# Two-layer modulated transformer with neighbourhood, latent and sliding-window attention and gated FFNs

A Trainium2 kernel in Tile, and a series of changes to it. Each change is traced through the code, then its result is given.

The kernel carries 512 latent and 256 context tokens as eight feature tiles of 128 partitions and applies modulated norms, attention and a gated feed-forward block per layer. Most matrix products run on `PE` as three passes over a high part and a remainder of each operand, gather in PSUM banks of 512 words, and are drained by `V` and `S`. Weights pass through the `wr`, `wh` and `wl` tags, operands through `b` and `st`, and temporaries through `p`; each tag has a fixed number of slots. Most modulation vectors come from the generator `all_mods`, which `bg` and `mod` advance between other work, while `side_work` generators run beside attention. The framework orders reads and writes of each tile and frees its slot after its last access, and `behind` adds scheduling edges that carry no data.

## The inputs

The reference program's inputs, by name, type and shape:

~~~text
x: float32 [1, 512, 1024]
c: float32 [1, 1024]
ctx: float32 [1, 256, 1024]
c_ctx: float32 [1024]
mod_w: float32 [2, 1024, 6144]
mod_b: float32 [2, 6144]
even_w_in: float32 [1, 1024, 1952]
mla_q_norm: float32 [1, 256]
mla_kv_norm: float32 [1, 128]
mla_w_q_up: float32 [1, 256, 768]
mla_w_uk: float32 [1, 8, 128, 64]
mla_w_uv: float32 [1, 8, 128, 64]
na_rel_bias: float32 [1, 8, 15, 31]
even_w_out: float32 [1, 1024, 1024]
odd_w_in: float32 [1, 1024, 1280]
swa_sinks: float32 [1, 16]
odd_w_out: float32 [1, 1024, 1024]
ffn_w_gate_up: float32 [2, 1024, 5632]
ffn_w_down: float32 [2, 2816, 1024]
final_norm: float32 [1024]
~~~

## The kernel

This version passes the check below. Parts that the changes do not touch are left out, as marked.

~~~python
from collections import deque
from contextlib import ExitStack, contextmanager
import numpy as np
import concourse.bass as bass
from concourse import mybir
from concourse._compat import with_exitstack
F32 = mybir.dt.float32
F32R = mybir.dt.float32r
AF = mybir.ActivationFunctionType
ALU = mybir.AluOpType
P = 128
D = 1024
KT = D // P
NL = 512
NX = 256
NT = NL + NX
GW = 64
NBLK = 4
EPS = 1e-6
BIG = -1e30
NFF = 22
DIRECT = (2, 3)
FIRST_STEPS = (5, 10), (6, 12)
CHUNKS = ((0, 4), (4, 4), (8, 4), (12, 4), (16, 3), (19, 3)), ((0, 3), (3, 3), (6, 4), (10, 4), (14, 4), (18, 4))
MLA_SCALE = 96.0 ** -0.5
LOWEST = -3.0e38
LATS = slice(0, NL)
CTXS = slice(NL, NT)
HT = NT // 2
TOK1, TOK2 = slice(0, HT), slice(HT, NT)
BUFS = dict(b=24, part=4, st=12, wr=3, wh=3, wl=3, p=8, ph=4, pl=4, sm=10, nb=2)
SIZES = dict(b=3072, st=3072, p=3072, nb=3072, wr=4096, wh=4096, wl=4096, ph=2048, pl=2048, sm=96)
PBUFS = dict(s=3, t=2, o=1, d=2)
LAG = 1
EV = "dr"
QF = 0
LQ, EACH = 50, 0
NR = "nb"
PE_MODS = ((0, 1), (0, 0), (0, 4), (0, 5))
KEEP = 1
OUTQ = 1
E1, EF = 1, 1
ORDER = ("2", "n3", "m", "")
AFTER = "012k5678"
DBG = 0.38
KC = (0, 1, 0)
VP = 0
TURN1, MANY = (0,), 0
RK, RQ, RL, SQ = (2, 0), (0, 0), (0, 0), 1
PT = (("p", "p", "p", "wr"), ("p", "p", "p", "wr"), ("p",))
COPY = ("vva", "vvva", "vva")
L3 = 50
SCHED = dict(schedule_with_timeline_sim=True)
TURN = ("ttd", "ttd", "td")
LOWER = 150
LOE = {(0, 2, 0): None, (0, 2, 1): None, (0, 5, 0): None, (0, 5, 1): 1, (1, 2, 0): None, (1, 2, 1): None, (1, 5, 0): None, (1, 5, 1): None}
PATTERN = ("fbsfbsfbbsfs",) * 3
BG = ((0, 0, 0, 0, 0), (2, 3), (0, 0), (0, 0))
FIRST = 2000
STEPS = ((2, 3, 4, 4), 5, 3)
HALVES = (slice(0, 256), slice(256, 512))
SWAP8 = [(i // 16) * 16 + (i % 16 + 8) % 16 for i in range(32)]
SWAP16 = [(i + 16) % 32 for i in range(32)]
HB = 8
NEAR = (((0, 0, 256), (256, NL, NX)), ((256, 128, 192), (448, 64, 64), (0, NL, NX)),
        ((256, 256, 192), (448, 192, 64), (0, NL, NX)), ((0, 256, 512),))
NEAR_TILES = ((0, 1, 4, 5), (4, 5, 1, 6), (4, 5, 2, 7), (2, 3, 4, 5))
def pieces(c):
    cut = [(slice(max(c.start, x.start), min(c.stop, x.stop)), v) for v, x in enumerate((LATS, CTXS))]
    return [(x, v) for x, v in cut if x.start < x.stop]
def span(n):
    return max(0, n - 1), min(NBLK, n + 2)
@with_exitstack
def hybrid_kernel(ctx: ExitStack, tc, I, out):
    nc = tc.nc
    sb = ctx.enter_context(tc.tile_pool(name="sb"))
    ps = ctx.enter_context(tc.tile_pool(name="ps", bufs=1, space=bass.MemoryType.PSUM))
    dr = ctx.enter_context(tc.tile_pool(name="dr", bufs=1, space=bass.MemoryType.DRAM))
    count = [0]
    def T(tag, shape, dt=F32):
        count[0] += 1
        if tag not in SIZES:
            return sb.tile(shape, dt, tag=tag, name=f"{tag}_{count[0]}", bufs=BUFS.get(tag, 1))
        n = int(np.prod(shape[1:]))
        t = sb.tile([P, SIZES[tag] // (2 if dt == mybir.dt.bfloat16 else 4)], dt, tag=tag, name=f"{tag}_{count[0]}",
                    bufs=BUFS[tag])[: shape[0], :n]
        if len(shape) == 3:
            t = t.rearrange("p (a b) -> p a b", a=shape[1])
        return t
    def B(dt=F32, tag="b"):
        return T(tag, [P, NT], dt)
    def PS(tag):
        count[0] += 1
        return ps.tile([P, 512], F32, tag=tag, name=f"ps{tag}_{count[0]}", bufs=PBUFS[tag])
    ring = [0]
    def PG():
        ring[0] += 1
        return PS("stsdtsd"[ring[0] % 7])
    V, S, G, PE = nc.vector, nc.scalar, nc.gpsimd, nc.tensor
    def dma(o, i, eng=None):
        return (eng or nc.sync).dma_start(f(o), f(i))
    def f(ap):
        return ap.bitcast(F32) if ap.dtype == F32R else ap
    silu, marks = [], {}
    def behind(ins, *before):
        for x in before:
            tc.add_manual_dep(ins.ins, x.ins.name, mybir.DependencyInfo(mybir.DependencyClass.NoSync,
                              mybir.DependencyReason.DATA), reason="products in one run")
        return ins
    def in_turn(*ins):
        for a, b in zip(ins, ins[1:]):
            behind(b, a)
    def const(name, shape, dt=F32, eng=None):
        t = T(name if dt is F32 else "nb", shape, F32)
        dma(t, I[name], eng)
        if dt is F32:
            return t
        r = T(name + "_r", shape, dt)
        marks["cast"] = behind(S.copy(r, t), *silu)
        return r
    cond_col, pick = T("cond_col", [P, KT, 32]), T("pick", [P, 2])
    dma(cond_col, I["cond_col"])
    cond = T("cond", [P, 2, D])
    X = [B() for _ in range(KT)]
    for k in range(KT):
        load = dma(X[k][:, LATS], I["xc"][k, :, LATS], (nc.sync, S)[k % 2])
    silu.append(behind(S.activation(cond_col, cond_col, AF.Silu), load))
    ident_r = const("ident", [P, P], F32R, G)
    ident_cast = marks["cast"]
    dma(pick, I["pick"], G)
    modb = const("modb", [P, 96], eng=G)
    def load_cond(v, load, use):
        behind(dma(cond[:, v, :], I["cond"][v].partition_broadcast(P)), load)
        behind(S.activation(cond[:, v, :], cond[:, v, :], AF.Silu), use)
    ident = f(ident_r)
    eps = T("eps", [P, 1])
    V.memset(eps, EPS)
    ones = T("ones", [P, P])
    V.memset(ones, 1.0)
    zeros = T("zeros", [P, 1])
    G.memset(zeros, 0.0)
    MOD, picks, started = {}, [], []
    dense, tile, late, first = [True], [-9], [], {}
    def mods_pe(l, comp, get):
        one = float(comp in (1, 4))
        for v in range(2):
            MOD[l, comp, v] = T(f"mod{l}{comp}{v}", [P, 8])
        for c in range(4):
            o = get()
            for k in range(KT):
                if k % 2 == 0:
                    if comp == 5:
                        if k == 4:
                            two = T("rope0", [P, 2, 512])
                        w = two[:, k // 2 - 2] if k > 3 else T("nb", [P, 512])
                    else:
                        w = T("st", [P, 512]) if comp == 1 else T(("ph", "pl")[k // 2 % 2], [P, 512])
                    (G if comp == 5 else nc.sync).dma_start(w, I["mod_wp"][PE_MODS.index((l, comp)), c, k // 2])
                g = slice(32 * (k % 4), 32 * (k % 4) + 32)
                PE.matmul(o[g, :NX], cond_col[:, k], w[:, NX * (k % 2) : NX * (k % 2) + NX], start=k < 4, stop=k > 3)
            t, d = T("p", [P, NX]), get()
            S.copy(t, o[:, :NX])
            for m in range(2):
                behind(PE.matmul(d[:, 2 * m : 2 * m + 2], t[:, m * P : (m + 1) * P], pick, start=True, stop=True), *picks)
            for v in range(2):
                r = MOD[l, comp, v][:, 2 * c : 2 * c + 2]
                at = l * 48 + comp * 8 + 2 * c
                V.scalar_tensor_tensor(r, d[:, :4].rearrange("p (m x) -> p m x", x=2)[:, :, v], one,
                                       modb[:, at : at + 2], op0=ALU.add, op1=ALU.add)
                for m in range(2):
                    MOD[l, comp, v, 2 * c + m] = r[:, m : m + 1]
            yield
    def mod_tile(l, comp, m, vecs):
        at, ts, one = l * 48 + comp * 8 + m, {}, float(comp in (1, 4))
        if late:
            w = late[0]()
            G.dma_start(w, I["mod_w"][at])
            for v in vecs:
                if (l, comp, v) not in MOD:
                    MOD[l, comp, v] = T(f"mod{l}{comp}{v}", [P, 8])
                    first[l, comp, v] = m
                V.tensor_tensor_reduce(out=T("p", [P, D], mybir.dt.bfloat16), in0=w, in1=cond[:, v, :], op0=ALU.mult, op1=ALU.add,
                                       scale=1.0, scalar=0.0, accum_out=MOD[l, comp, v][:, m : m + 1])
                if m == KT - 1:
# ... lines 185 to 196 left out
        if dense[0]:
# ... lines 198 to 210 left out
            if 1 in vecs:
# ... lines 212 to 222 left out
                if rs:
                    V.tensor_tensor(ts[1], rs[0], rs[1], op=ALU.add)
                V.scalar_tensor_tensor(ts[1], ts[1], one, modb[:, at : at + 1], op0=ALU.add, op1=ALU.add)
                MOD[l, comp, 1, m] = ts[1]
                yield
            return
        w = T("wr", [P, D])
        dma(w, I["mod_w"][at])
        for v, t in ts.items():
            junk = T("pl", [P, D], mybir.dt.bfloat16)
            V.tensor_tensor_reduce(out=junk, in0=w, in1=cond[:, v, :], op0=ALU.mult, op1=ALU.add, scale=1.0, scalar=0.0,
                                   accum_out=t)
            V.scalar_tensor_tensor(t, t, one, modb[:, at : at + 1], op0=ALU.add, op1=ALU.add)
            MOD[l, comp, v, m] = t
            yield
    def component(l, comp):
        if (l, comp) in PE_MODS:
            yield from mods_pe(l, comp, PG if dense[0] else PQ)
            return
        for m in range(KT):
            yield from mod_tile(l, comp, m, (0, 1))
    def all_mods():
        for comp in (2, 4, 3, 5):
            yield from component(0, comp)
        for comp in (1, 0):
            yield from component(1, comp)
        for comp in (2, 4, 3, 5):
            for m in range(KT):
                yield from mod_tile(1, comp, m, (0,))
    mods = all_mods()
    def bg(n=1):
        for _ in range(n):
            next(mods, None)
    def mod(*which):
        while which not in MOD:
            bg()
        return MOD[which]
    def load_w(src, kt, m, eng=None, tag=None, after=()):
        r = T("wr", [P, kt * m])
        dma(r, src)
        h, lo = (B(F32R, tag)[:, : kt * m] if tag else T(x, [P, kt * m], F32R) for x in ("wh", "wl"))
        behind(S.copy(h, r), *after[:1])
        behind((G if eng else V).tensor_tensor(lo, r, f(h), op=ALU.subtract), *after[1:])
        return tuple(x.rearrange("p (k m) -> p k m", k=kt) for x in (h, lo))
    def mm3(outs, w, mov, first=True, last=True):
        wh, wl = w
        n = len(mov)
        begin = None
# ... lines 271 to 276 left out
        return begin
    def banks(cols, get, rows=P):
        return [(get()[:rows, : c.stop - c.start], c) for c in cols]
    def PQ():
        return PS("d")
    outs = [0, None]
    def PO():
        if PBUFS["o"] > 1:
            return PS("o")[:, :NX]
        outs[0] += 1
        return outs[1][:, HALVES[outs[0] % 2]]
    def split(src, eng=None, dst=None):
        p, n = src.shape
        h, lo = dst or (B(F32R), B(F32R))
        marks["cast"] = S.copy(h[:p, :n], src)
        marks["split"] = (eng or V).tensor_tensor(lo[:p, :n], src, f(h[:p, :n]), op=ALU.subtract)
        return h, lo
    def spread(o, col):
        return PE.transpose(o, col, ident)
    def square_sum(acc, src, c, tag="p", eng=None):
        n = c.stop - c.start
        t = B(tag=tag)
        marks["square"] = S.activation(t[:, :n], src[:, c], AF.Square)
        if acc is None:
            return t
        marks["add"] = (eng or V).tensor_tensor(acc[:, :n], acc[:, :n], t[:, :n], op=ALU.add)
        return acc
    def rstd(acc, nfeat, c, r, get=PQ, tag="p"):
        n, accs = c.stop - c.start, [x for x in acc if x is not None] if type(acc) is list else [acc]
        m, d = n // P, get()
        col = T("sm", [P, 6, 2]).rearrange("p a b -> p (a b)")[:, :m]
        for i in range(m):
            for j, a in enumerate(accs):
                marks["sum"] = PE.matmul(d[:, i : i + 1], a[:, i * P : (i + 1) * P], ones[:, :1], start=j == 0,
                                         stop=j == len(accs) - 1)
        marks["root"] = S.activation(col, d[:, :m], AF.Sqrt, bias=eps, scale=1.0 / nfeat)
        marks["diag"] = V.reciprocal(col, col)
        for i in range(0, n, 512):
            w = min(512, n - i)
            d = get() if r is not None else PS("o")
            for j in range(0, w, P):
                at = (i + j) // P
                marks["spread"] = spread(d[:, j : j + P], col[:, at : at + 1].to_broadcast([P, P]))
            if r is None:
                return d
            S.copy(r[:, c.start + i : c.start + i + w], d[:, :w])
    class Columns:
        def __init__(self, bank, start):
            self.bank, self.start = bank, start
        def __getitem__(self, at):
            return self.bank[:, at[1].start - self.start : at[1].stop - self.start]
    def rms(srcs, c, r, get=PQ, tag="p"):
        acc = None
        for s in srcs:
            acc = square_sum(acc, s, c, tag)
        rstd(acc, P * len(srcs), c, r, get, tag)
    def modulate(dst, src, k, r, l, comp, v, c, eng=None, after=()):
        t = B(tag="p")
        h, lo = dst
        sc, sh = mod(l, comp + 1, v, k), mod(l, comp, v, k)
        marks["scaled"] = behind(V.scalar_tensor_tensor(t[:, c], src[:, c], sc, r[:, c], op0=ALU.mult, op1=ALU.mult), *after)
        marks["high"] = S.activation(h[:, c], t[:, c], AF.Identity, bias=sh, scale=1.0)
        return V.scalar_tensor_tensor(lo[:, c], t[:, c], sh, f(h[:, c]), op0=ALU.add, op1=ALU.subtract)
    class Norm:
        def __init__(self, src, use, eng=None, order=range(KT), two=None):
            self.src, self.use, self.eng, self.acc, self.order, self.two, self.marks = src, use, eng, None, order, two, {}
        def add(self, k, c):
            if c is self.two:
                self.acc = self.acc if k else [None, None]
                i = k // 4
                self.acc[i] = square_sum(self.acc[i], self.src[k], c, eng=(G, V)[i])
                if k == KT - 2:
                    n = c.stop - c.start
                    V.tensor_tensor(self.acc[1][:, :n], self.acc[1][:, :n], self.acc[0][:, :n], op=ALU.add)
                    self.acc[0] = None
            else:
                self.acc = square_sum(self.acc if k else None, self.src[k], c, eng=self.eng if k < KT - 1 else None)
        def rest(self, acc, c, v):
            self.marks[c.start] = own = dict(marks)
            r = Columns(rstd(acc, D, c, None, PG), c.start)
            own.update({x: marks[x] for x in ("sum", "root", "diag", "spread")})
            yield
            for k in self.order:
                self.use(k, r, c, v)
                yield
    def modulated(src, l, comp, eng=None, two=None):
        res, done = [], []
        def use(k, r, c, v):
            if k == len(res):
                res.append((B(F32R), B(F32R)))
            done.append(modulate(res[k], src[k], k, r, l, comp, v, c, eng, done[-2:-1]))
        return Norm(src, use, eng, two=two), res
    def rope(dst, src, tabs, swap, scale=1.0, tag="b", eng=None):
        p = src.shape[0]
        x, y = B(tag=tag), B(tag=tag)
        S.activation(x[:p, LATS], src, AF.Copy, scale=scale)
        V.stream_shuffle(y[:p, LATS], x[:p, LATS], mask=swap)
        eng = eng or G
        eng.tensor_tensor(x[:p, LATS], x[:p, LATS], tabs[:p, 0, :], op=ALU.mult)
        eng.tensor_tensor(y[:p, LATS], y[:p, LATS], tabs[:p, 1, :], op=ALU.mult)
# ... lines 377 to 388 left out
    def copy(dst, src):
        turns[1:] = [turns[1] + 1] if turns[1:] else [1]
        if COPY[phase[0]][turns[1] % len(COPY[phase[0]])] == "v":
            return V.tensor_copy(dst, src)
        return S.copy(dst, src)
# ... lines 394 to 442 left out
    def exps(p, c, nm, dn):
        S.activation(p[:, c], p[:, c], AF.Exp, bias=nm, scale=-1.0, accum_out=dn)
    def take(p, c, s, bias, start, nm):
        V.tensor_tensor_reduce(out=p[:, c], in0=s, in1=bias, op0=ALU.add, op1=ALU.min, scale=-1.0, scalar=start,
                               accum_out=nm)
    class Head:
        def __init__(self, side, scores, v, reach, bias, start, sums, mins):
            self.side, self.scores, self.v, self.reach, self.bias, self.start = side, scores, v, reach, bias, start
            self.dn = lambda q: sums[:, q, side : side + 1]
            self.mx = lambda q: mins[:, q, side : side + 1]
# ... lines 453 to 502 left out
    def pair_jobs(hs, po, ctx_q, then):
        for qs in (((4, 5),) if ctx_q else ()) + ((0, 1), (2, 3)):
            c = slice(qs[0] * P, qs[0] * P + NX)
            yield job([(h, qs) for h in hs], lambda o, c=c: S.copy(po[:, c], o), then if qs[0] == 2 else None)
# ... lines 507 to 509 left out
            def use(o, qs=qs):
                for i, x in enumerate(qs):
                    c = slice(x[0] * P, (x[-1] + 1) * P)
                    S.copy(po[r, c], o[64 * i : 64 * i + 64, : c.stop - c.start])
            yield job([(h, x) for x in qs], use, then if qs[0][0] == 0 else None)
    @contextmanager
    def shifted(by):
        tc.cur_priority += by
        yield
        tc.cur_priority -= by
# ... lines 520 to 529 left out
    def drain(gen=None):
        while side_work and (gen is None or gen in side_work):
            step()
    rate, len_jobs = [(0, 0)], [1]
    def attend(jobs, lag=LAG):
# ... lines 535 to 557 left out
        for j in todo:
            for _ in j:
                pass
    def new_q(tag="st"):
        return [B(F32R, tag) for _ in range(2)]
    def new_k(tag="st"):
        return [(B(F32R, tag), B(F32R, tag)) for _ in range(2)]
    def put_q(ts, scale, hi=None, lo=None, after=()):
# ... lines 566 to 574 left out
        return use
    def put_k(ks, copies=True, hi=None):
        def use(src, c):
            for side, (k1, k2) in enumerate(ks):
# ... lines 579 to 588 left out
    def put(t, rows=P, scale=1.0):
        def use(src, c):
            marks["put"] = S.activation(t[:rows, c], src, AF.Copy, scale=scale)
        return use
    def stacked_scores(t1, ks):
        def scores(o, q, keys):
            x = t1[:, q * P : (q + 1) * P]
            PE.matmul(o, x, ks[0][:, keys], start=True, stop=False)
            PE.matmul(o, x, ks[1][:, keys], start=False, stop=True)
        return scores
    r = B(tag="nb")
    A = [(B(F32R), B(F32R)) for _ in range(KT)]
    def three(o, a, b, first, last):
        ins = PE.matmul(o, a[0], b[0], start=first, stop=False)
        PE.matmul(o, a[0], b[1], start=False, stop=False)
        return ins, PE.matmul(o, a[1], b[0], start=False, stop=last)
    def project(src, use, cols=(LATS, CTXS), m=P, every=2, eng=None, w=None, get=PQ):
        w = w or load_w(src, KT, m, eng)
        for c in cols:
# ... lines 608 to 613 left out
    def put_vs(vs, kt, o):
        return [copy(vs[p][:, kt * P : (kt + 1) * P], o[:, p * P : (p + 1) * P]) for p in range(4)]
    def keys_of(v, side, mixed=None):
        def get(kt):
            t, i = (v, kt) if kt < 6 else (mixed, kt - 6)
            return t[:, i * P + 64 * side : i * P + 64 * side + 64]
        return get
    ov = [PS(x) for x in "ssstdd"]
    turn = [0]
    def PM():
        turn[0] += 1
        return PS("ot"[turn[0] % 2])
    tip = []
    def run(first, last):
        behind(first, *tip)
        tip[:] = [last]
# ... lines 630 to 637 left out
    def norm_spread(col, c):
        d = PM()[:, : c.stop - c.start]
        ins = [spread(d[:, i * P : (i + 1) * P], col[:, i : i + 1].to_broadcast([P, P])) for i in range((c.stop - c.start) // P)]
        run(ins[0], ins[-1])
        S.copy(r[:, c], d)
    fetched = []
    def fetch(o, i):
        fetched[:] = [behind(dma(o, i), *fetched)]
        return fetched[0]
# ... lines 647 to 680 left out
    def latent(k, between=None):
        for t in range(4):
            start_products(k, t)
            if t == 0 and between:
                between()
    def context(k):
        modulate(A[k], X[k], k, r, 0, 0, 1, CTXS)
        for t in (4, 5):
            start_products(k, t)
    def start_products(k, t):
        run(*three(ov[t], [x[:, t * P : (t + 1) * P] for x in A[k]], starts[k], k == 0, k == KT - 1))
# ... lines 692 to 743 left out
        def between():
            for comp, o in sums:
                chunk_put(comp, c + 1, o)
                turns_of.extend((marks["sums"], marks["mod"]))
# ... lines 748 to 752 left out
    VN = [B() for _ in range(4)]
    sets = [(new_q(), new_k()) for _ in range(2)]
    for t in range(6):
        started[:] = put_vs(VN, t, ov[t])
    def beside(gen):
        side_work.append(gen)
        return gen
    def nb_tiles(h):
        ts = [T("nb", [P, NT]) for i in range(2)]
        for i in range(2):
            dma(ts[i], I["nb"][h, i])
        cut = (slice(0, 512), slice(256, 768), slice(256, 768), slice(0, 512))
        return lambda n: ts[n // 2][:, cut[n]]
    def put_rope(t, tabs, swap, rows=P, scale=1.0, tag="b", eng=None):
        def use(src, c):
            if c is LATS:
                rope(t[:rows, c], src, tabs, swap, scale, tag, eng)
            else:
                S.activation(t[:rows, c], src, AF.Copy, scale=scale)
        return use
# ... lines 773 to 812 left out
    def projections():
# ... lines 814 to 816 left out
        for x in AFTER:
# ... lines 818 to 823 left out
            else:
                raws.append(B(tag="p"))
                i = int(x) - 5
                yield from project(I["w_in0"][(2, 6, 3, 7)[i]], put(raws[i], scale=(0.125, 1.0)[i % 2]), get=PG)
    def split_pair(p):
        tag = ("b", "st")[p - 2]
        q, k = raws[2 * p - 4 : 2 * p - 2]
        how = S.copy, G.tensor_copy, V.tensor_copy
        sets.append((new_q(tag), new_k(tag)))
        put_q(sets[p][0], None, how[RQ[p - 2]], (G, V)[RL[p - 2]])(q, slice(0, NT))
        yield
        put_k(sets[p][1], KC[1], how[RK[p - 2]])(k, slice(0, NT))
        yield
    def finish(po, sums, nq):
        finish_pair(po, sums, nq)
        yield
    def cut(w, a, m):
        return w[0][:, :, a : a + m], w[1][:, :, a : a + m]
    def up(w, mov, use):
        for c in (LATS, CTXS):
            o = banks([c], PQ)
            mm3(o, w, mov)
            use(*o[0])
            yield
    VM, KR, QR, KA, QA, ready = [], [], [], [], ([], []), []
    kn, qn, wu = [], [], {}
    ROPE, NOPE, USED = (slice(64, 96), slice(32, 64)), (slice(0, 64), slice(64, 128)), (slice(0, 96), slice(0, 128))
    def latent_norms():
        groups = [(lat_raw[2:], 2), (lat_raw[:2], 0)]
        yield from gained(groups)
        wu["ckv"], wu["cq"] = groups
    def mla_prepare():
        wu["kv"] = load_w(I["w_ukv"], 2, 512, G)
        w = load_w(I["w_qr"], 2, 256, G)
# ... lines 858 to 888 left out
    def latent_operands(h):
# ... lines 890 to 892 left out
        if p < 2:
# ... lines 894 to 898 left out
            if p == 0:
                for i in range(2):
                    V.tensor_copy(KA[s][i][ROPE[s]], KR[i][:32])
        (ka, kc), (qa, qb) = KA[s], QA[s][p % 2]
        for x, (hi, lo) in ((kn[p], (ka, kc)), (qn[p], (qa, qb))):
            S.copy(hi[r], x[r])
            (V if "l" in EV and p < 1 else G).tensor_tensor(lo[r], x[r], f(hi[r]), op=ALU.subtract)
        for t, x in zip((qa, qb), QR[h // 4]):
            if "d" in EV:
                dma(t[ROPE[s]], x[rr])
            else:
                G.dma_start(t[ROPE[s]], x[rr])
        def scores(o, q, keys):
            q = slice(q * P, (q + 1) * P)
            PE.matmul(o, qa[u, q], ka[u, keys], start=True, stop=False)
            PE.matmul(o, qb[u, q], ka[u, keys], start=False, stop=False)
            PE.matmul(o, qa[u, q], kc[u, keys], start=False, stop=True)
        return scores
    VX = []
    def mix():
        t = B()
        for i in range(2):
            VX.append(t[:, 2 * P * i : 2 * P * i + 2 * P])
            v = VN[len(VX) - 1]
            for r, c in ((slice(0, 64), slice(2 * P, 4 * P)), (slice(64, 128), slice(0, 2 * P))):
                G.tensor_copy(VX[-1][r], v[r, c])
    def na_jobs():
        for p in range(4):
            if p == 3:
                lower[0] = L3
            for x in ORDER[p]:
                beside(split_pair(int(x)) if x in "23" else {"n": latent_norms, "m": mla_prepare}[x]())
            rate[0] = STEPS[0][p], BG[0][p]
            if p % 2 == 0:
                mix()
            po = B()
            sums, mins = T("sm", [P, 6, 2]), T("sm", [P, 6, 2])
            hs = []
            for s in range(2):
                t1, ks = sets[p]
                hs.append(Head(s, stacked_scores(t1[s], ks[s]), keys_of(VN[p], s, VX[p]), None, nb_tiles(2 * p + s), -LOWEST, sums, mins))
            yield from pair_jobs(hs, po, True, finish(po, sums, 6))
            while len(sets) < min(p + 2, 4):
                step()
            ON.append(po)
    i = 0
    for _ in projections():
        i += 1
        bg(int(i * DBG) - int(i * DBG - DBG))
    dense[0] = False
    attend(na_jobs())
    drain()
    def in_rows(src, dst=None):
        h, lo = dst or (B(F32R), B(F32R))
        half_blocks = lambda x: x[:, LATS].rearrange("p (n r c) -> p r n c", n=GW // HB, c=HB)
        rows = lambda x: x[:, LATS].rearrange("p (r n c) -> p r n c", n=GW // HB, c=HB)
# ... lines 955 to 959 left out
    OM, O = [], []
# ... lines 961 to 984 left out
    H = []
    for k in range(KT):
        t = B()
        dma(t, I["xn"][k])
        H.append(t)
    O += [in_rows(o, (B(F32R, "st"), B(F32R, "st"))) for o in OM]
    def add_residual(m, o, l, comp, v, c, dst=None, base=None):
        base = base or H[m]
        if c is TOK2:
            for x, v in pieces(c):
                ins = add_residual(m, o[:, x.start - HT : x.stop - HT], l, comp, v, x, dst, base)
            return ins
        g = mod(l, comp, v, m)
        return V.scalar_tensor_tensor((dst or base)[:, c], o, g, base[:, c], op0=ALU.mult, op1=ALU.add)
    def fetched(m, c, tag="p"):
        t = B(tag=tag)
        G.dma_start(t[:, c], home[m][:, c])
        return t
    ahead, soon = {}, []
    def kept_w(src, m):
        if 2 < m < 6:
            soon.append(load_w(I["w_in1"][(8, 9, 0)[m - 3]], KT, P))
        if m in ahead:
            return ahead[m]
        r, t = T("wr", [P, 384]), T("nb", [P, NT], F32R) if m < 2 else B(F32R, "st")
        dma(r, src(m))
        return tuple(x.rearrange("p (k m) -> p k m", k=3) for x in parts(r, t[:, :384], t[:, 384:]))
    def output(src, mov, l, comp, streams, norm, units, dst=None, keep=False, base=None, wait=0):
        rest, kept, done = iter(()), [], []
        for i, (c, v) in enumerate(streams):
            if i and norm.two:
                next(rest)
                own = norm.marks[streams[0][0].start]
            before = done[-1:] + ([marks["add"]] if i and norm.two else [])
            for m in range(KT):
                w = kept[m] if keep and i else keep(src, m) if callable(keep) else load_w(src(m), len(mov), P, LOE[l, comp, i], "b" if keep else None)
                if keep and i == 0:
                    kept.append(w)
                o = banks([c], PG)
                ins = mm3(o, w, mov)
                if i and norm.two:
                    behind(ins, *(own[x] for x in {2: ("sum",), 4: ("spread",)}.get(m, ())))
                    before = before + [own["diag"]] if m == 2 else before
                done.append(behind(add_residual(m, o[0][0], l, comp, v, c, dst and dst[m], base and base(m, c)), *before))
                if c is TOK1:
                    G.dma_start(home[m], H[m])
                norm.add(m, c)
                if i and norm.two:
                    behind(marks["square"], own["root"])
                if m >= wait:
                    next(rest, None)
                bg(units[i])
            for _ in rest:
                pass
            rest = norm.rest(norm.acc, c, v)
        for _ in rest:
            pass
    STREAMS0 = ((LATS, 0), (CTXS, 1))
    STREAMS1 = ((HALVES[0], 0), (HALVES[1], 0))
    home = [dr.tile([P, NT], F32, name=f"home{k}") for k in range(KT)]
    near_done, near_cast = [], []
    def combined(src, l, comp, c1, c2):
# ... lines 1047 to 1050 left out
        def unit(tag):
            if not room.get(tag):
                t = B(F32R, tag)
                room[tag] = [t[:, i * w : i * w + w] for i in range(NT // w)]
            return room[tag].pop(0)
        def modulated_to(t, src, k, r, c, at, after=()):
            for x, v in pieces(c):
                d = t[:, at + x.start - c.start : at + x.stop - c.start]
                behind(V.scalar_tensor_tensor(d, src[:, x], mod(l, comp + 1, v, k), r[:, x], op0=ALU.mult, op1=ALU.mult), *after)
                S.activation(d, d, AF.Identity, bias=mod(l, comp, v, k), scale=1.0)
# ... lines 1061 to 1106 left out
        return Norm(src, use, G if l else None, (0, 4, 1, 5, 2, 6, 3, 7)), ops, sums
    def parts(t, h, lo, after=()):
        S.copy(h, t)
        behind(V.tensor_tensor(lo, t, f(h), op=ALU.subtract), *after)
        return h, lo
    norm, ops, sums = combined(H, 0, 3, TOK1, TOK2)
    output(lambda m: I["w_out0"][m], O, 0, 2, ((TOK2, 0), (TOK1, 0)), norm, BG[2])
    def product(o, w, x, first=False):
        for k in range(4):
            wh, wl = (y[:, k * P : k * P + P] for y in w)
            xh, xl = x[k]
            PE.matmul(o, wh, xh, start=first and k == 0, stop=False, skip_group_check=not first)
            PE.matmul(o, wh, xl, start=False, stop=False, skip_group_check=not first)
            PE.matmul(o, wl, xh, start=False, stop=k == 3, skip_group_check=not first)
    class Pair:
        def __init__(self, l, j, ops, cs, tag, after=()):
            self.after = after
            self.l, self.j, self.ops, self.c1, self.c2 = l, j, ops, *cs
            self.w, self.dst = self.c1.stop, [B(F32R, tag) for _ in range(2)]
# ... lines 1126 to 1146 left out
        def head(self):
            self.weights()
            self.s, self.t = B(tag="p"), B(tag="p")
            self.z, x = (PG()[:, : self.w] for _ in range(2))
            product(self.z, self.g1, self.ops["11"], True)
            product(x, self.g2, self.ops["21"], True)
            S.copy(self.t[:, self.c2], self.z)
            V.tensor_tensor(self.s[:, self.c1], x, self.t[:, self.c2], op=ALU.add)
            S.activation(self.s[:, self.c1], self.s[:, self.c1], AF.Silu)
        def body(self):
            self.y = PG()[:, : self.w]
            product(self.z, self.s2, self.ops["T2"])
            S.copy(self.t[:, self.c1], self.z)
            product(self.y, self.s3, self.ops["T3"], True)
            product(self.z, self.s1, self.ops["T1"])
            S.copy(self.t[:, self.c2], self.z)
            V.tensor_tensor(self.t[:, self.c2], self.y, self.t[:, self.c2], op=ALU.add)
        def tail(self):
            product(self.z, self.s4, self.ops["22"])
            marks["silu"] = S.activation(self.s[:, self.c2], self.z, AF.Silu)
            product(self.y, self.u2, self.ops["T4"])
            V.tensor_tensor(self.t[:, self.c1], self.y, self.t[:, self.c1], op=ALU.add)
            for c in (self.c2, self.c1) if self.w > NX else (slice(0, 2 * self.w),):
                V.tensor_tensor(self.s[:, c], self.s[:, c], self.t[:, c], op=ALU.mult)
                parts(self.s[:, c], *(x[:, c] for x in self.dst))
    def first_pairs(l, ops, cs, tags, own):
        panels = [(j, i) for j in range(DIRECT[l]) for i in range(2)]
        tiles = [([B(F32R, tags[j]) for _ in range(2)], B(tag="p")) for j in range(DIRECT[l])]
        ws = {}
        def half(ns, second):
            for n in ns:
                if n not in ws:
                    ws[n] = load_w(I["w_gu"][l, panels[n][0], panels[n][1]], KT, P,
                                   after=(own["square"], own["add"]) if n == 2 else ())
            c, a, os = cs[second], (("11", "21"), ("12", "22"))[second], [PG()[:, : cs[0].stop] for _ in ns]
            for x, k in enumerate((0, 4, 1, 5, 2, 6, 3, 7)):
                for n, o in zip(ns, os):
                    after = when.pop(len(steps), ())
                    steps.append(behind(three(o, [y[:, k] for y in ws[n]], ops[a[k // 4]][k % 4], x == 0, x == 7)[0], *after))
            for n, o in zip(ns, os):
                (j, i), (dst, s) = panels[n], tiles[panels[n][0]]
                if i == 0:
                    behind(S.activation(s[:, c], o, AF.Silu), near_cast[3])
                else:
                    V.tensor_tensor(s[:, c], s[:, c], o, op=ALU.mult)
                    parts(s[:, c], *(x[:, c] for x in dst))
        steps, when = [], {FIRST_STEPS[l][i]: (own[x],) for i, x in enumerate(("sum", "spread"))}
        ns = range(min(3, len(panels)))
        for n in ns:
            half([n], 1)
        half(ns, 0)
        picks.append(steps[-1])
        if l == 0:
            bg(1)
        for n in range(3, len(panels)):
            half([n], 1)
            half([n], 0)
        return [x for x, _ in tiles]
    def ffn(l, ops, sums, cs, tags, own, more, down, final):
        for ci, (k0, kc) in enumerate(CHUNKS[l]):
            hs, last = [], None
            for j in range(k0, k0 + kc):
                if j == 0:
                    hs.extend(first_pairs(l, ops, cs, tags, own))
                    if l == 0:
                        bg(1)
                    sums()
                elif j >= DIRECT[l]:
                    p = Pair(l, j, ops, cs, tags[j - k0], (near_done[3],) if j == DIRECT[l] and l == 0 else ())
                    p.head()
                    if last:
                        last.tail()
                    p.body()
                    hs.append(p.dst)
                    last = p
                bg(more(j))
            src = lambda m: I["w_dn"][l, m, :, k0 * P : (k0 + kc) * P]
            ahead.clear()
            ahead[0] = load_w(src(0), kc, P) if l or ci < len(CHUNKS[l]) - 1 else kept_w(src, 0)
            if last:
                last.tail()
            if ci < len(CHUNKS[l]) - 1:
                for m in range(KT):
                    down(m, lambda: ahead.get(m) or load_w(src(m), kc, P), hs)
            else:
                final(src, hs)
    new = []
    norm1, A = modulated(new, 1, 0, G, LATS)
    def down0(m, w, hs):
        t = fetched(m, slice(0, NT))
        o = banks((LATS, CTXS), PG)
        mm3(o, w(), hs)
        for i, (x, c) in enumerate(o):
            add_residual(m, x, 0, 5, i, c, None, t)
        G.dma_start(home[m], t)
    def final0(src, hs):
        new.extend(B() for _ in range(KT))
        old = [fetched(m, slice(0, NT), "b") for m in range(KT)]
        output(src, hs, 0, 5, STREAMS0, norm1, BG[3], new, kept_w, lambda m, c: old[m], 1)
    ffn(0, ops, sums, (TOK1, TOK2), ("st", "st", "b", "b"), norm.marks[0], lambda j: BG[1][j > 9] if j > 3 else j > 1, down0, final0)
    H = new
    parked = []
    for k in range(KT):
        t = dr.tile([P, NL], F32, name=f"parked{k}")
        behind(S.dma_start(t, H[k][:, LATS]), norm1.marks[0]["root"])
        parked.append(t)
    rope1 = T("rope0", [P, 2, NL])
    dma(rope1, I["rope1"])
    mask = T("nb", [P, 384])
    dma(mask, I["swa_mask"])
    sink_bc = const("sink_bc", [P, 16])
    sink_neg = T("sink_neg", [P, 16])
    behind(V.tensor_scalar(sink_neg, sink_bc, -1.0, None, op0=ALU.mult), *started)
    sets = {}
    def swa_queries(p, every=1, get=PQ):
        q, sets[p] = B(), new_q()
        yield from project(I["w_in1"][p], put_rope(q, rope1, SWAP16, scale=0.125), (LATS,), every=every, get=get)
        put_q(sets[p], None)(q[:, LATS], LATS)
    k32, v32, KS = B(), B(), new_k()
# ... lines 1266 to 1280 left out
    VS = B()
# ... lines 1282 to 1286 left out
    def swa_bias(n):
        a, z = span(n)
        return mask[:, (a - n + 1) * P : (z - n + 1) * P]
    OS, O = [], []
# ... lines 1291 to 1314 left out
    lower[0] = LOWER
    rate[0] = STEPS[2], 0
    attend(swa_jobs())
    drain()
    H = []
    for k in range(KT):
        t = B()
        dma(t[:, LATS], parked[k])
        H.append(t)
    O = [split(o[:, LATS], dst=(B(F32R, "st"), B(F32R))) for o in OS]
    norm, ops, sums = combined(H, 1, 3, *HALVES)
    output(lambda m: I["w_out1"][m], O, 1, 2, ((HALVES[1], 0), (HALVES[0], 0)), norm, (0, 0), wait=1)
    fn = const("final_norm", [P, 8])
    def down1(m, w, hs):
        o = PG()
        mm3([(o, LATS)], w(), hs)
        add_residual(m, o, 1, 5, 0, LATS)
    def final1(src, hs):
        behind(S.activation(T("part", [P, 1]), eps, AF.Sqrt), marks["silu"])
        kept, first = [], []
        def root(sq, d):
            ins = []
            for a in sq:
                for i in range(2):
                    x = PE.matmul(d[:, i : i + 1], a[:, i * P : (i + 1) * P], ones[:, :1], start=not ins,
                                  stop=a is sq[-1], skip_group_check=True)
                    ins = [behind(x, *ins)]
            col = T("sm", [P, 6, 2]).rearrange("p a b -> p (a b)")[:, :2]
            S.activation(col, d[:, :2], AF.Sqrt, bias=eps, scale=1.0 / D)
            return ins[0], col, V.reciprocal(col, col)
        def factors(col):
            d = PS("o")[:, :NX]
            return d, [spread(d[:, i * P : (i + 1) * P], col[:, i : i + 1].to_broadcast([P, P])) for i in range(2)][-1]
        def outputs(d, c, ms, queues):
            res = []
            for m in ms:
                o = B(tag="p")
                res.append(V.scalar_tensor_tensor(o[:, c], H[m][:, c], fn[:, m : m + 1], d, op0=ALU.mult, op1=ALU.mult))
                queues[m % len(queues)].dma_start(out[m, :, c], o[:, c])
            return res
        def square(m, c, sq):
            t = B(tag="p")[:, :NX]
            S.activation(t, H[m][:, c], AF.Square)
            if m in (0, 4, 6, 7):
                sq.append(t)
                return []
            return [(G if m < 4 else V).tensor_tensor(sq[-1], sq[-1], t, op=ALU.add)][m < 4 :]
        for c in HALVES:
            sq, turn = [], []
            for m in range(KT):
                if c is HALVES[0]:
                    kept.append(ahead.get(m) or load_w(src(m), len(hs), P, None, "b"))
                elif m == 2:
                    last, col, ins = root(first, PQ())
# ... lines 1369 to 1389 left out
def _panels(w, m=P):
    k, n = w.shape
    return np.ascontiguousarray(w.reshape(k // P, P, n // m, m).transpose(2, 1, 0, 3)).reshape(n // m, P, -1)
def _rope_table(pos, half, rep):
# ... lines 1394 to 1399 left out
    return np.ascontiguousarray(np.tile(np.concatenate(rows), (rep, 1, 1)).astype(np.float32))
def _arrange(a):
# ... lines 1402 to 1449 left out
    r["sink_bc"] = np.tile(s[None], (P, 1))
# ... lines 1451 to 1456 left out
_INS = ['x', 'c', 'ctx', 'c_ctx', 'mod_w', 'mod_b', 'even_w_in', 'mla_q_norm', 'mla_kv_norm', 'mla_w_q_up',
        'mla_w_uk', 'mla_w_uv', 'na_rel_bias', 'even_w_out', 'odd_w_in', 'swa_sinks', 'odd_w_out',
        'ffn_w_gate_up', 'ffn_w_down', 'final_norm']
_OUTS = [((1, 512, 1024), 'float32')]
def kernel(**inputs):
# ... lines 1462 to 1468 left out
    for name, a in _arrange({n: _np.asarray(inputs[n]) for n in _INS}).items():
        arrays[f"in_{name}_dram"] = a
        args[name] = nc.dram_tensor(f"in_{name}_dram", a.shape, _mybir.dt.from_np(a.dtype), kind="ExternalInput").ap()
    out = nc.dram_tensor("out_0_dram", (KT, P, NL), F32, kind="ExternalOutput").ap()
# ... lines 1473 to 1478 left out
~~~

## The check

Each version is built for the chip and then run in the instruction-level simulator with its race detector on. The run must end, and the outputs must be finite and agree with the reference within bounds. A version can fail by a data race (a PSUM bank conflict among them), a semaphore race, a deadlock, NaN or inf, wrong values, a read of memory that it has not written, or a refusal by the build. The simulator fills memory that was never written with NaN and refuses most reads of bytes that still belong to an earlier tile. Tile gives a tile its slot at its first write; tiles of one tag take their slots in the order in which the code first writes them, while other ready work may be reordered; a deadlock over slots is found when the kernel is built.

## Change 1, to the kernel above

~~~diff
--- before.py
+++ after.py
@@ -1333,15 +1333,13 @@
         behind(S.activation(T("part", [P, 1]), eps, AF.Sqrt), marks["silu"])
         kept, first = [], []
         def root(sq, d):
-            ins = []
             for a in sq:
                 for i in range(2):
-                    x = PE.matmul(d[:, i : i + 1], a[:, i * P : (i + 1) * P], ones[:, :1], start=not ins,
-                                  stop=a is sq[-1], skip_group_check=True)
-                    ins = [behind(x, *ins)]
+                    ins = PE.matmul(d[:, i : i + 1], a[:, i * P : (i + 1) * P], ones[:, :1], start=a is sq[0],
+                                    stop=a is sq[-1], skip_group_check=True)
             col = T("sm", [P, 6, 2]).rearrange("p a b -> p (a b)")[:, :2]
             S.activation(col, d[:, :2], AF.Sqrt, bias=eps, scale=1.0 / D)
-            return ins[0], col, V.reciprocal(col, col)
+            return ins, col, V.reciprocal(col, col)
         def factors(col):
             d = PS("o")[:, :NX]
             return d, [spread(d[:, i * P : (i + 1) * P], col[:, i : i + 1].to_broadcast([P, P])) for i in range(2)][-1]
~~~

In `root`, the change sets `start` on the first matmul of both columns of `d`, drops the `behind` chain between the matmuls, and returns the last matmul as `ins`, which the old code returned as `ins[0]`. Two things are to be checked: whether each column of `d` ends as the sum over all tiles in `sq`, and whether instructions ordered by the returned `ins` still have a valid order.

`PQ()` hands `root` one PSUM bank, and both columns of `d` lie in it on the same 128 partitions. With `start=a is sq[0]` the flag is set on two matmuls, first for `i` 0 and then for `i` 1. The Trainium skill's PSUM page states that a starting matmul clears the written-bits of the whole 2 KiB bank on the quadrants it writes, and that a matmul without the flag overwrites where a bit is clear. The start for column 1 therefore clears the bit of column 0, and the matmul of `sq[1]` overwrites column 0 instead of adding. Column 1 keeps every term.

`square` appends at `m in (0, 4, 6, 7)`, so `sq[0]` holds the squares of `m` 0 to 3, which is 512 of the 1024 features.

The returned `ins` is still a `PE` matmul, and an edge that `behind` adds to or from it carries no data, so it cannot restore the lost term. The reciprocal root in `col[:, 0:1]` is too large, and `outputs` scales the first 128 tokens of a half by it.

Verdict: it gives wrong values.

Result: the version gave wrong values.

~~~text
output 0 (1, 512, 1024): relative error 2.865e-01 (under 2e-2 is asked for); farthest at (0, 296, 277): 91.7818374633789 for 60.91548156738281
~~~

## Change 2, to the kernel above

~~~diff
--- before.py
+++ after.py
@@ -21,7 +21,7 @@
 NFF = 22
 DIRECT = (2, 3)
 FIRST_STEPS = (5, 10), (6, 12)
-CHUNKS = ((0, 4), (4, 4), (8, 4), (12, 4), (16, 3), (19, 3)), ((0, 3), (3, 3), (6, 4), (10, 4), (14, 4), (18, 4))
+CHUNKS = ((0, 4), (4, 4), (8, 4), (12, 4), (16, 4), (20, 2)), ((0, 3), (3, 3), (6, 4), (10, 4), (14, 4), (18, 4))
 MLA_SCALE = 96.0 ** -0.5
 LOWEST = -3.0e38
 LATS = slice(0, NL)
@@ -305,10 +305,11 @@
         n, accs = c.stop - c.start, [x for x in acc if x is not None] if type(acc) is list else [acc]
         m, d = n // P, get()
         col = T("sm", [P, 6, 2]).rearrange("p a b -> p (a b)")[:, :m]
-        for i in range(m):
-            for j, a in enumerate(accs):
-                marks["sum"] = PE.matmul(d[:, i : i + 1], a[:, i * P : (i + 1) * P], ones[:, :1], start=j == 0,
-                                         stop=j == len(accs) - 1)
+        for j, a in enumerate(accs):
+            for i in range(m):
+                x = PE.matmul(d[:, i : i + 1], a[:, i * P : (i + 1) * P], ones[:, :1], start=i + j == 0,
+                              stop=j == len(accs) - 1, skip_group_check=True)
+                marks["sum"] = behind(x, *([marks["sum"]] if i + j else []))
         marks["root"] = S.activation(col, d[:, :m], AF.Sqrt, bias=eps, scale=1.0 / nfeat)
         marks["diag"] = V.reciprocal(col, col)
         for i in range(0, n, 512):
@@ -1004,11 +1005,18 @@
     def kept_w(src, m):
         if 2 < m < 6:
             soon.append(load_w(I["w_in1"][(8, 9, 0)[m - 3]], KT, P))
-        if m in ahead:
-            return ahead[m]
-        r, t = T("wr", [P, 384]), T("nb", [P, NT], F32R) if m < 2 else B(F32R, "st")
-        dma(r, src(m))
-        return tuple(x.rearrange("p (k m) -> p k m", k=3) for x in parts(r, t[:, :384], t[:, 384:]))
+        return ahead[m]
+    def keep_groups(k0, kc):
+        n = NT // (kc * P)
+        for a in range(0, KT, n):
+            z = min(a + n, KT)
+            r, t = T("wr", [P, n * kc * P]), [T("nb", [P, NT], F32R) if a == 0 else B(F32R, "st") for _ in range(2)]
+            c = slice(0, (z - a) * kc * P)
+            dma(r[:, c].rearrange("p (m c) -> p m c", m=z - a),
+                I["w_dn"][0, a:z, :, k0 * P : (k0 + kc) * P].rearrange("m p c -> p m c"))
+            parts(r[:, c], *(x[:, c] for x in t))
+            for m in range(a, z):
+                ahead[m] = tuple(x[:, (m - a) * kc * P : (m + 1 - a) * kc * P].rearrange("p (k m) -> p k m", k=kc) for x in t)
     def output(src, mov, l, comp, streams, norm, units, dst=None, keep=False, base=None, wait=0):
         rest, kept, done = iter(()), [], []
         for i, (c, v) in enumerate(streams):
@@ -1205,6 +1213,7 @@
     def ffn(l, ops, sums, cs, tags, own, more, down, final):
         for ci, (k0, kc) in enumerate(CHUNKS[l]):
             hs, last = [], None
+            ahead.clear()
             for j in range(k0, k0 + kc):
                 if j == 0:
                     hs.extend(first_pairs(l, ops, cs, tags, own))
@@ -1216,13 +1225,16 @@
                     p.head()
                     if last:
                         last.tail()
+                    if l == 0 and j == NFF - 1:
+                        keep_groups(k0, kc)
                     p.body()
                     hs.append(p.dst)
                     last = p
                 bg(more(j))
             src = lambda m: I["w_dn"][l, m, :, k0 * P : (k0 + kc) * P]
-            ahead.clear()
-            ahead[0] = load_w(src(0), kc, P) if l or ci < len(CHUNKS[l]) - 1 else kept_w(src, 0)
+            if l or ci < len(CHUNKS[l]) - 1:
+                ahead.clear()
+                ahead[0] = load_w(src(0), kc, P)
             if last:
                 last.tail()
             if ci < len(CHUNKS[l]) - 1:
@@ -1248,7 +1260,7 @@
     parked = []
     for k in range(KT):
         t = dr.tile([P, NL], F32, name=f"parked{k}")
-        behind(S.dma_start(t, H[k][:, LATS]), norm1.marks[0]["root"])
+        behind(nc.sync.dma_start(t, H[k][:, LATS]), norm1.marks[0]["root"])
         parked.append(t)
     rope1 = T("rope0", [P, 2, NL])
     dma(rope1, I["rope1"])
~~~

The change regroups the last layer-0 chunks, preloads the final `w_dn` panels in `keep_groups`, reorders `rstd`'s matmuls under one `start`, and issues the `parked` stores from `nc.sync`. Two things are to be checked: whether every column of `d` in `rstd` sums all of `accs`, and whether the `nb`, `st` and `wr` tiles of `keep_groups` get slots and hold all eight `ahead` entries until `output` reads them.

`d` in `rstd` is one PSUM bank, and `start=i + j == 0` is true for one matmul only. By the Trainium skill's PSUM page that flag clears the written-bits of the whole bank; a later matmul overwrites where its bit is clear and adds where it is set. Column `i` is overwritten at `j` 0 and added to at every later `j`. The `behind` on `marks["sum"]` keeps the clearing matmul first, so every column sums all of `accs`.

`keep_groups(20, 2)` has `n` = 768 // 256 = 3, giving groups `m` 0–2, 3–5 and 6–7. The first fills both `nb` slots, and the others take four `st` tiles. Each `wr` tile uses at most 768 of 1024 words and is free after `parts`. Pair 20, these groups and pair 21 need 2 + 4 + 2 = 8 of 12 `st` slots together. Pair 21's products wait for neither the groups nor `dst`, so any operands of `ops` that hold other `st` slots are freed and no circle forms. `ahead.clear()` runs before the loop over `j`; all eight entries reach `kept_w`, and their slots last through the matmuls of `output`.

Verdict: it passes the check.

Result: the version passed the check.

## Change 3, to the kernel above

~~~diff
--- before.py
+++ after.py
@@ -1221,8 +1221,9 @@
                     last = p
                 bg(more(j))
             src = lambda m: I["w_dn"][l, m, :, k0 * P : (k0 + kc) * P]
-            ahead.clear()
-            ahead[0] = load_w(src(0), kc, P) if l or ci < len(CHUNKS[l]) - 1 else kept_w(src, 0)
+            if l or ci < len(CHUNKS[l]) - 1:
+                ahead.clear()
+                ahead[0] = load_w(src(0), kc, P)
             if last:
                 last.tail()
             if ci < len(CHUNKS[l]) - 1:
@@ -1248,7 +1249,7 @@
     parked = []
     for k in range(KT):
         t = dr.tile([P, NL], F32, name=f"parked{k}")
-        behind(S.dma_start(t, H[k][:, LATS]), norm1.marks[0]["root"])
+        behind(nc.sync.dma_start(t, H[k][:, LATS]), norm1.marks[0]["root"])
         parked.append(t)
     rope1 = T("rope0", [P, 2, NL])
     dma(rope1, I["rope1"])
~~~

The change skips `ahead.clear()` and the early `kept_w(src, 0)` call in the last layer-0 chunk, and issues the `parked` stores from `nc.sync`. Two things are to be checked: whether the `parked` stores read `H[k]` while its tiles hold the layer's result, and whether what `kept_w` returns for `m` 0 is the last chunk's `w_dn` panel in live slots.

After `ffn` of layer 0, `H = new`, and those tiles are written by `add_residual` through `dst and dst[m]`. Each `parked` store reads `H[k][:, LATS]`. The framework makes the store wait for that write and keeps the slot until the store has read it, whichever queue issues it, so this place holds.

The last two entries of `CHUNKS[0]` are `(16, 3)` and `(19, 3)`. At the fifth chunk `ahead[0] = load_w(src(0), kc, P)` loads the panel of hidden blocks 16 to 18. At the sixth, `l or ci < len(CHUNKS[l]) - 1` is `0 or 5 < 5`, which is false, so nothing clears or replaces that entry. `output` then calls `keep(src, 0)`; `kept_w` finds 0 in `ahead` and returns it before `dma(r, src(m))`.

Both panels have `kc` 3, so the shapes agree, and the later matmuls keep the old tiles' slots live. For `m` 0 the activations of blocks 19 to 21 meet the weights of blocks 16 to 18, in both streams because `kept` reuses the panel. Features 0 to 127 of the layer's result are wrong and flow to the output.

Verdict: it gives wrong values.

Result: the version gave wrong values.

~~~text
output 0 (1, 512, 1024): relative error 2.233e-02 (under 2e-2 is asked for); farthest at (0, 390, 84): 5.683403015136719 for 9.905402183532715
~~~

## Change 4, on top of change 2

~~~diff
--- before.py
+++ after.py
@@ -307,9 +307,8 @@
         col = T("sm", [P, 6, 2]).rearrange("p a b -> p (a b)")[:, :m]
         for j, a in enumerate(accs):
             for i in range(m):
-                x = PE.matmul(d[:, i : i + 1], a[:, i * P : (i + 1) * P], ones[:, :1], start=i + j == 0,
-                              stop=j == len(accs) - 1, skip_group_check=True)
-                marks["sum"] = behind(x, *([marks["sum"]] if i + j else []))
+                marks["sum"] = PE.matmul(d[:, i : i + 1], a[:, i * P : (i + 1) * P], ones[:, :1], start=j == 0,
+                                         stop=j == len(accs) - 1, skip_group_check=True)
         marks["root"] = S.activation(col, d[:, :m], AF.Sqrt, bias=eps, scale=1.0 / nfeat)
         marks["diag"] = V.reciprocal(col, col)
         for i in range(0, n, 512):
@@ -343,13 +342,9 @@
             self.src, self.use, self.eng, self.acc, self.order, self.two, self.marks = src, use, eng, None, order, two, {}
         def add(self, k, c):
             if c is self.two:
-                self.acc = self.acc if k else [None, None]
-                i = k // 4
-                self.acc[i] = square_sum(self.acc[i], self.src[k], c, eng=(G, V)[i])
-                if k == KT - 2:
-                    n = c.stop - c.start
-                    V.tensor_tensor(self.acc[1][:, :n], self.acc[1][:, :n], self.acc[0][:, :n], op=ALU.add)
-                    self.acc[0] = None
+                self.acc = self.acc if k else [None] * 3
+                i = (k > 3) + (k > 6)
+                self.acc[i] = square_sum(self.acc[i], self.src[k], c, eng=(G, V, V)[i])
             else:
                 self.acc = square_sum(self.acc if k else None, self.src[k], c, eng=self.eng if k < KT - 1 else None)
         def rest(self, acc, c, v):
@@ -1260,7 +1255,7 @@
     parked = []
     for k in range(KT):
         t = dr.tile([P, NL], F32, name=f"parked{k}")
-        behind(nc.sync.dma_start(t, H[k][:, LATS]), norm1.marks[0]["root"])
+        behind(S.dma_start(t, H[k][:, LATS]), norm1.marks[0]["root"])
         parked.append(t)
     rope1 = T("rope0", [P, 2, NL])
     dma(rope1, I["rope1"])
~~~

The change sets `start=j == 0` for every column in `rstd`, drops the `behind` chain there, keeps three partial sums in `Norm.add`, and issues the `parked` stores from `S`. Two things are to be checked: whether the tiles in `self.acc` keep their `p` slots until the matmuls of `rstd` read them, and whether every column of `d` accumulates the products of all of `accs`.

`square_sum` draws each partial sum from tag `p`, which has 8 slots; `self.acc` keeps three tiles, for `k` 0–3, 4–6 and 7, beside one temporary square at a time. `output` traces the matmuls of `rstd` by `next(rest)` before the second stream starts, and the framework holds each tile until those reads are done. The slots are kept.

For `LATS`, `m` in `rstd` is 512 // 128 = 4, and all four columns lie in one PSUM bank. At `j` 0 four matmuls carry `start=j == 0`, one after another. The Trainium skill's PSUM page states that each start clears the written-bits of the whole 2 KiB bank on its quadrants, so after the fourth only column 3 has its bit set. At `j` 1 the matmuls into columns 0, 1 and 2 find clear bits and overwrite; at `j` 2 they add.

Those columns thus lack `accs[0]`, the squares of `k` 0 to 3, which is half of the features. The factor for tokens 0 to 383 comes out too large, `norm1` scales layer 1's inputs by it, and the attention result added to the residual is wrong.

Verdict: it gives wrong values.

Result: the version gave wrong values.

~~~text
output 0 (1, 512, 1024): relative error 3.651e-02 (under 2e-2 is asked for); farthest at (0, 237, 161): -6.644168376922607 for -1.3298945426940918
~~~
